# A change to a kernel

A Trainium2 kernel in Tile. Each change is traced through the code before it is run; then its result is given, and at the end why.

## The inputs

From the reference program:

~~~python
D_MODEL = 2048
BATCH = 1
SEQ = 256
DEPTH = 1
POOL_WIDTH = D_MODEL // 2
POOL_WINDOWS = (2, 4, 8, 16)
N_POOL_GROUPS = len(POOL_WINDOWS)
POOL_GROUP = POOL_WIDTH // N_POOL_GROUPS
N_Q_HEADS = 16
N_KV_HEADS = 4
GROUP = N_Q_HEADS // N_KV_HEADS
HEAD_DIM = D_MODEL // N_Q_HEADS
NSA_WIDTH = N_Q_HEADS * HEAD_DIM
KV_WIDTH = N_KV_HEADS * HEAD_DIM
CMP_BLOCK = 32
CMP_STRIDE = 16
CMP_HIDDEN = 2 * HEAD_DIM
SEL_BLOCK = 64
N_SEL = 16
WINDOW = 512
Q_BLOCK = 128
ROPE_THETA = 10000.0
EPS = 1e-6
NEG = -1e30
FORCE = 1e6
N_BRANCHES = 2
IN_SPLITS = (POOL_WIDTH, POOL_WIDTH, NSA_WIDTH, KV_WIDTH, KV_WIDTH, KV_WIDTH, KV_WIDTH,
             KV_WIDTH, KV_WIDTH, NSA_WIDTH, 3 * N_Q_HEADS)
D_IN = sum(IN_SPLITS)
HEAD_DIM_2 = 128
N_HEADS_A = D_MODEL // 256
N_KV_A = max(1, N_HEADS_A // 4)
N_HEADS_B = D_MODEL // 256
GRID_W = 64
NA_ROWS = 8
NA_COLS = 16
ROPE_AXIS_DIM = HEAD_DIM_2 // 2
D_FF = -(-(8 * D_MODEL) // (3 * 256)) * 256
NORM_EPS = 1e-6
def setup_inputs(seed=0):
    out = dict(first_inputs(seed))
    for name, value in second_inputs(seed + 1).items():
        if name != "x":
            out[name + "_2"] = value
    return out
def setup_inputs(seed=0):
    import zlib
    import numpy as np
    out = dict(_drawn_inputs(seed))
    spreads = {}
    factors = {'cmp_pe_k': 8.0,
     'cmp_w1_k': 3.286,
     'cmp_w2_k': 3.148,
     'cmp_pe_v': 7.384,
     'b_merge': 8.0,
     'b_ada_2': 3.214,
     'norm1_w_2': 8.0,
     'q_norm_w_2': 8.0,
     'k_norm_w_2': 8.0,
     'nat_rpb_2': 8.0,
     'norm2_w_2': 3.652}
    for name, (base, spread) in spreads.items():
        noise = np.random.default_rng([zlib.crc32(name.encode()), seed]).standard_normal(out[name].shape)
        drawn = base * np.exp(spread * noise) if base else spread * noise
        out[name] = __import__('jax').numpy.asarray(drawn.astype(out[name].dtype))
    for name, factor in factors.items():
        out[name] = (out[name] * factor).astype(out[name].dtype)
    return out
~~~

## The kernel

This version passes the check below. Parts that the changes do not touch are left out, as marked.

~~~python
from collections import deque
from contextlib import ExitStack
import numpy as np
import concourse.bass as bass
import concourse.tile as tile
from concourse import mybir
from concourse._compat import with_exitstack
F32 = mybir.dt.float32
F32R = mybir.dt.float32r
AF = mybir.ActivationFunctionType
ALU = mybir.AluOpType
AX = mybir.AxisListType
PSUM = bass.MemoryType.PSUM
D = 2048
S = 256
KD = D // 128
# ... lines 17 to 19 left out
SCALE = 128.0 ** -0.5
# ... lines 21 to 34 left out
HI_BUFS = 4
LOOK = HI_BUFS - 1
ST_BUFS = 3
class Job:
    def __init__(self, src, units, width=2048, kind="w"):
        self.src = src
        self.units = units
        self.width = width
        self.kind = kind
        self.before = None
        self.st = None
@with_exitstack
def two_block_kernel(ctx: ExitStack, tc: tile.TileContext, A, out: bass.AP):
    nc = tc.nc
    const = ctx.enter_context(tc.tile_pool(name="const", bufs=1))
    arena = ctx.enter_context(tc.tile_pool(name="arena", bufs=1))
    wts = ctx.enter_context(tc.tile_pool(name="wts", bufs=1))
    work = ctx.enter_context(tc.tile_pool(name="work", bufs=1))
    psum = ctx.enter_context(tc.tile_pool(name="psum", bufs=1, space=PSUM))
    ctx.enter_context(tc.manual_schedule())
    V, ACT, PE, SP = nc.vector, nc.scalar, nc.tensor, nc.sync
    def big(name, dtype=F32, shape=(128, KD, S)):
        return arena.tile(list(shape), dtype, tag="L16", name=name, bufs=7)
    def quarter(name):
        return arena.tile([128, 4, S], F32, tag="S4", name=name, bufs=4)
    def t1(name="t1"):
        return work.tile([128, S], F32, tag="t1", name=name, bufs=5)
    def sml(w, name="sml"):
        return work.tile([128, w], F32, tag="sml", name=name, bufs=16, padded_shape=[128, 16])
    def p_mm(name="mm"):
        return psum.tile([128, 512], F32, tag="mm", name=name, bufs=3)
    def p_sc(name="sc"):
        return psum.tile([128, 512], F32, tag="sc", name=name, bufs=2)
    def p_tp(name="tp"):
        return psum.tile([128, 512], F32, tag="tp", name=name, bufs=2)
    def p_pv(name="pv"):
        return psum.tile([128, 512], F32, tag="pv", name=name, bufs=1)
    def tt(o, a, b, op):
        V.tensor_tensor(o, a, b, op)
    def mul(o, a, b):
        V.tensor_tensor(o, a, b, ALU.mult)
    def add(o, a, b):
        V.tensor_tensor(o, a, b, ALU.add)
# ... lines 78 to 82 left out
    xt = big("xt")
    ACT.dma_start(cols, A["cols"])
    for qd in range(4):
        SP.dma_start(xt[:, 4 * qd:4 * qd + 4], A["xT"][:, 4 * qd:4 * qd + 4])
    ACT.dma_start(tabs, A["tabs"])
    def col(name, i=0, n=1):
        o, _ = COLS[name]
        return cols[:, o + i:o + i + n]
    def tab(name):
        o, w = TABS[name]
        return tabs[:, o:o + w]
    ident = tab("ident")
    ones = const.tile([128, 128], F32, name="ones")
    V.memset(ones, 1.0)
    eps = const.tile([128, 1], F32, name="eps")
    V.memset(eps, EPS)
    mod = const.tile([128, 96], F32, name="mod")
# ... lines 100 to 114 stand in the diff
            if it is not None:
                it[age]()
                if age == len(it) - 1:
                    pipe[age] = None
        while pipe and pipe[-1] is None:
            pipe.pop()
    def drain():
        while bg or items or any(x is not None for x in pipe):
            tick()
    def ws(src, K, order, rhs, post, N=S):
        tiles = [(n, k) for n in order for k in range(K)]
        st = {}
        def unit(part):
            def f(hi, lo):
                for j, (n, k) in enumerate(part):
                    if k == 0:
                        st[n] = p_mm()
                    ps = st[n][:, :N]
                    xh, xl = rhs(n, k)
                    wh, wl = hi[:, j * 128:(j + 1) * 128], lo[:, j * 128:(j + 1) * 128]
                    PE.matmul(ps, wh, xh, start=(k == 0), stop=False)
                    PE.matmul(ps, wh, xl, start=False, stop=False)
                    PE.matmul(ps, wl, xh, start=False, stop=(k == K - 1))
                    if k == K - 1:
                        post(n, st.pop(n)[:, :N])
            return f
        jobs = []
        assert len(tiles) % 16 == 0
        for i in range(0, len(tiles), 16):
            jobs.append(Job(src[i // 16], [unit(tiles[i:i + 8]), unit(tiles[i + 8:i + 16])]))
        return jobs
    def astat(src, N, lhs, post, K=KD, width=2048):
        kc = width // N
        st = {}
        def unit(ks):
            def f(hi, lo):
                for j, k in enumerate(ks):
                    if k == 0:
                        st[0], st[1] = p_mm(), p_mm()
                    xh, xl = lhs(k)
                    wh, wl = hi[:, j * N:(j + 1) * N], lo[:, j * N:(j + 1) * N]
                    for t in range(2):
                        sl = slice(t * 128, (t + 1) * 128)
                        ps = st[t][:, :N]
                        PE.matmul(ps, xh[:, sl], wh, start=(k == 0), stop=False)
                        PE.matmul(ps, xl[:, sl], wh, start=False, stop=False)
                        PE.matmul(ps, xh[:, sl], wl, start=False, stop=(k == K - 1))
                    if k == K - 1:
                        for t in range(2):
                            post(t, st.pop(t)[:, :N])
            return f
        jobs = []
        for i in range(0, K, kc):
            ks = list(range(i, i + kc))
            jobs.append(Job(src[i // kc], [unit(ks[:kc // 2]), unit(ks[kc // 2:])], width=width))
        return jobs
    ada_jobs = deque()
    ada_acc = {}
    def ada_reduce(p):
# ... lines 174 to 185 stand in the diff
            src = A["ada"][_k * 256:(_k + 1) * 256, _p * 1024:(_p + 1) * 1024]
            j = Job(src.rearrange("(a p) n -> p a n", p=128), None, kind="ada")
            j.p, j.k = _p, _k
            ada_jobs.append(j)
    def load(j):
        j.st = wts.tile([128, 2048], F32, tag="stage", name="stage", bufs=ST_BUFS)
        dst = j.st[:, :j.width]
# ... lines 193 to 195 left out
    def split(j, half):
        if j.kind == "ada":
            if j.k == 0:
                ada_reduce(j.p - 1)()
                ada_acc[j.p] = work.tile([128, 1024], F32, tag="ada", name="ada", bufs=1)
            acc = ada_acc[j.p]
            for a in range(2):
                w = j.st[:, a * 1024:(a + 1) * 1024]
                k = 2 * j.k + a
                if k == 0:
                    V.tensor_scalar(acc, w, cact[:, 0:1], None, op0=ALU.mult)
# ... lines 207 to 213 stand in the diff
        lo = wts.tile([128, 1024], F32R, tag="lo", name="lo", bufs=HI_BUFS)[:, :h]
        src = j.st[:, half * h:(half + 1) * h]
        split_to(hi, lo, src)
        return hi, lo
    class Stream:
        def __init__(self):
            self.jobs = []
            self.units = []
# ... lines 222 to 224 left out
            self.hl = {}
        def add(self, jobs):
            for j in jobs:
                i = len(self.jobs)
                self.jobs.append(j)
                if j.kind == "ada":
                    self.units.append((i, 0, True))
                else:
                    self.units += [(i, 0, False), (i, 1, True)]
        def start_loads(self):
            while self.n_load < min(ST_BUFS, len(self.jobs)):
                load(self.jobs[self.n_load])
                self.n_load += 1
        def split_one(self):
            if self.n_split >= len(self.units):
                return
            i, half, last = self.units[self.n_split]
            j = self.jobs[i]
            self.hl[self.n_split] = split(j, half)
            self.n_split += 1
            if last and self.n_load < len(self.jobs):
                nj = self.jobs[self.n_load]
                load(nj)
                self.n_load += 1
        def weight_units(self, a, b):
            return sum(1 for u in range(a, b) if self.jobs[self.units[u][0]].kind == "w")
        def step(self):
            u = self.n_mm
            i, half, last = self.units[u]
            j = self.jobs[i]
            while self.n_split < len(self.units) and self.weight_units(u, self.n_split) < HI_BUFS:
                self.split_one()
            hl = self.hl.pop(u)
            self.n_mm += 1
            if j.kind == "ada":
                return
            if half == 0 and j.before is not None:
                j.before()
            j.units[half](*hl)
            if last:
                tick()
        def run(self, upto=None):
            end = len(self.units) if upto is None else upto
            while self.n_mm < end:
                self.step()
    stream = Stream()
    def rope(ps, dst, cos, sin):
        a, b = t1("rs"), t1("rc")
        mul(a[0:64], ps[64:128], sin[64:128])
        mul(a[64:128], ps[0:64], sin[0:64])
        mul(b, ps, cos)
        add(dst, a, b)
    def sums(acc, m):
        ps = p_pv("sums")
        for j in range(m):
            for t in range(2):
                PE.matmul(ps[:, 2 * j + t:2 * j + t + 1], acc[:, j, t * 128:(t + 1) * 128],
                          ones[:, 0:1], start=True, stop=True)
        return ps
    def rstd_of(src, n):
        r = sml(n, "rstd")
        ACT.activation(r, src, AF.Sqrt, bias=eps, scale=1.0 / D)
        V.reciprocal(r, r)
        return r
    def spread(rcol, name):
        dg = t1("dg")
        for t in range(2):
            V.tensor_scalar(dg[:, t * 128:(t + 1) * 128], ident, rcol[:, t:t + 1], None, op0=ALU.mult)
        ps = p_pv("spread")
        PE.matmul(ps[:, :S], ones, dg, start=True, stop=True)
# ... lines 295 to 304 stand in the diff
    W2 = pool_a[:, 2720:2720 + 544].rearrange("p (n t) -> p n t", n=2)
    pooled = big("pooled", F32R, (128, 2, 8, S))
    graw = big("graw", F32, (128, 8, S))
    nc.gpsimd.memset(pool_a, 0.0)
    def post_up(n, ps):
        mul(U[:, n, 16:], ps, R["bc"])
        if n % 2 == 1:
            g = n // 2
            cur, w = U[:, n - 1:n + 1], 1
            for nxt in (W1, W2, W1, W2)[:g + 1]:
                add(nxt[:, :, 16:], cur[:, :, 16:], cur[:, :, 16 - w:272 - w])
# ... lines 316 to 334 left out
    gm = {}
# ... lines 336 to 338 left out
        ACT.activation(b, a, AF.Sigmoid, bias=col("b_merge", n))
        gm[n] = b
    def post_po(n, ps):
        mul(R["part"][:, n], ps, gm.pop(n))
    def alloc_kv():
        kv = big("kv", F32, (128, 4, 1024))
        R["ks"] = kv[:, 0].rearrange("p (h t) -> p h t", h=4)
        R["kw"] = kv[:, 1].rearrange("p (h t) -> p h t", h=4)
        R["vs"] = kv[:, 2].rearrange("p (t n) -> p t n", t=2)
        R["vw"] = kv[:, 3].rearrange("p (t n) -> p t n", t=2)
        R["kraw"] = quarter("kraw")
        R["vraw"] = quarter("vraw")
        R["w2c"] = quarter("w2c")[:, 0:2].rearrange("p a (b e) -> p (a b) e", e=128)
        SP.dma_start(R["w2c"], A["w2c"])
# ... lines 353 to 358 stand in the diff
                add(kbf[:, a * 16:(a + 1) * 16, h, :],
                    rv[:, h, a:a + 15, :].rearrange("p n b -> p b n"),
# ... lines 361 to 367 stand in the diff
            if n == 3:
                R["kbk"] = kb_build(R["kraw"], col("pe_k", 0, 32))
        elif n < 8:
            mul(R["vraw"][:, n - 4], ps, R["bc"])
        elif n < 12:
            rope(ps, R["ks"][:, n - 8], tab("cos"), tab("sin"))
        else:
            rope(ps, R["kw"][:, n - 12], tab("cos"), tab("sin"))
    def post_v(dst):
        def f(t, ps):
# ... lines 378 to 386 stand in the diff
    vrep = const.tile([128, 4, 128], F32, name="vrep")
    def cmp_jobs(src, c, key):
        st = {}
        def unit(ls):
# ... lines 391 to 413 stand in the diff
            PE.matmul(ps[:, :64], R["w2c"][:, f2], hdn[:, 0, f2].rearrange("p h n -> p (h n)"),
                      start=(f2 == 0), stop=(f2 == 1))
        p4 = ps[:, :64].rearrange("p (h n) -> p h n", h=4)
        a, b = t1("kca"), t1("kcb")
        a4, b4 = (x[:, :64].rearrange("p (h n) -> p h n", h=4) for x in (a, b))
        cs = col("cosc", 0, 16)[:, None, :].to_broadcast([128, 4, 16])
        sn = col("sinc", 0, 16)[:, None, :].to_broadcast([128, 4, 16])
        mul(a4[0:64], p4[64:128], sn[64:128])
        mul(a4[64:128], p4[0:64], sn[0:64])
        mul(b4, p4, cs)
        add(kcT, a4, b4)
    def cmp_v():
        hrep = quarter("hrep").rearrange("p (f g) (r c) -> p f (g r) c", f=2, c=128)
        for f2 in range(2):
# ... lines 428 to 430 left out
        ps = p_pv("vc")
# ... lines 432 to 450 left out
    def push_group(g):
        pc = {}
        def c_s():
# ... lines 454 to 468 left out
        def c_n():
            e = pc["e"]
            s = sml(8, "smc")
            V.tensor_reduce(s, e, axis=AX.X, op=ALU.add)
            V.reciprocal(s, s)
            mul(s.rearrange("p (t h) -> p t h", t=2), s.rearrange("p (t h) -> p t h", t=2),
                gates[:, :, g * 4:g * 4 + 4, 0])
            mul(e, e, s[:, :, None].to_broadcast([128, 8, 16]))
            m1 = col("cm01", 0, 32).rearrange("p (t n) -> p t n", t=2)
            for t in range(2):
                mul(e[:, t * 4:t * 4 + 4], e[:, t * 4:t * 4 + 4],
                    m1[:, t][:, None, :].to_broadcast([128, 4, 16]))
        def c_t():
            tp = p_tp("tpc")
# ... lines 483 to 492 stand in the diff
        st = {}
        def s():
            sc = p_sc().rearrange("p (b k) -> p b k", b=2)
            q = qT[g][:, hh, t * 128:(t + 1) * 128]
            for b, kk in enumerate(("ks", "kw")):
                PE.matmul(sc[:, b, :n], q, R[kk][:, g, :n], start=True, stop=True)
            sm = work.tile([128, 2, S], F32, tag="sm", name="sm", bufs=2)
            add(sm[:, :, :n], sc[:, :, :n],
                tab("causal")[:, S - n:][:, None, :].to_broadcast([128, 2, n]))
            mx = sml(2, "mx")
            V.tensor_reduce(mx, sm[:, :, :n], axis=AX.X, op=ALU.max)
            V.tensor_scalar(mx, mx, -SCALE, None, op0=ALU.mult)
# ... lines 505 to 509 left out
        def nrm():
            sm, ss = st["sm"], st["ss"]
            V.reciprocal(ss, ss)
            mul(ss, ss, gates[:, t, h, 1:3])
            for b in range(2):
                ACT.activation(sm[:, b, :n], sm[:, b, :n], AF.Copy, scale=ss[:, b:b + 1])
        def tr():
            tp = p_tp().rearrange("p (b k) -> p b k", b=4)
            nb = 2 * (t + 1)
            for b in range(2):
                for kt in range(t + 1):
                    PE.transpose(tp[:, b * (t + 1) + kt], st["sm"][:, b, kt * 128:(kt + 1) * 128], ident)
# ... lines 522 to 532 stand in the diff
                              start=False, stop=(b == 1 and kt == t))
            of = t1("of")[:, :128]
            sl = slice(t * 128, (t + 1) * 128)
            mul(of, o, sg[g][:, hh, sl])
            if "o_hi" not in R:
                R["o_hi"], R["o_lo"] = big("o_hi", F32R), big("o_lo", F32R)
            split_to(R["o_hi"][:, h, sl], R["o_lo"][:, h, sl], of)
        return [s, nrm, tr, pv]
    def post_m1(n, ps):
        if n == 0:
            R["gm1"] = big("gm1")
        mul(R["gm1"][:, n], ps, R["bc"])
# ... lines 545 to 547 left out
        b = work.tile([128, S], F32, tag="gm", name="gm", bufs=3)
# ... lines 549 to 552 left out
    def load_xres():
# ... lines 554 to 556 left out
        R["acc"] = work.tile([128, 2, S], F32, tag="pT", name="acc", bufs=1)
    def sq_acc(n, x, scaled):
        acc = R["acc"]
        dst = acc if n == 0 else work.tile([128, 2, S], F32, tag="sm", name="sq", bufs=2)
# ... lines 561 to 569 left out
    up_gp = ws(A["wp"], KD, range(8), rhs_h, post_up) + ws(A["wp"][8:], KD, range(8), rhs_h, post_gp)
# ... lines 571 to 573 left out
    mix = ws(A["wmix"], 2, range(8), rhs_mix, post_mix)
    mix[0].before = alloc_y
    def rhs_y(n, k):
        return R["y"][:, 0, k], R["y"][:, 1, k]
    m0 = ws(A["wm0"], KD, range(16), rhs_h, post_m0)
    po = ws(A["wpo"], 8, range(16), rhs_y, post_po)
    mpo = []
    for i in range(8):
        mpo += [m0[2 * i], m0[2 * i + 1], po[i]]
# ... lines 583 to 596 stand in the diff
    for g in range(1, 4):
        qgm += qg[8 * g:8 * g + 8] + m1[2 * g - 2:2 * g]
    qgm += m1[6:]
    def rhs_o(n, k):
        return R["o_hi"][:, k], R["o_lo"][:, k]
    def rhs_m(n, k):
        return R["m_hi"][:, k], R["m_lo"][:, k]
    no = ws(A["wno"], KD, range(16), rhs_o, post_no)
    no[0].before = drain
    wo = ws(A["wo"], KD, range(16), rhs_m, post_wo)
    wo[0].before = load_xres
    def mixed(jobs, every, n_max):
        res, n = [], 0
        for i, j in enumerate(jobs):
            res.append(j)
            if (i + 1) % every == 0 and n < n_max and ada_jobs:
                res.append(ada_jobs.popleft())
                n += 1
# ... lines 615 to 712 stand in the diff
        kr = work.tile([128, S], F32, tag="gm", name="kr", bufs=3)
        rope(ps, kr, R["cos2k"], R["sin2k"])
        def f():
            p = p_pv("kms")
            PE.matmul(p[:, :S], ones, sqk, start=True, stop=True)
# ... lines 718 to 769 stand in the diff
            mx, ss = sml(2, "mx"), sml(2, "ss")
            if which == "a":
                V.tensor_reduce(mx, sc, axis=AX.X, op=ALU.max)
                mul(mx, mx, nscq[:, h])
# ... lines 774 to 780 stand in the diff
                src = sm
            for t in range(2):
                ACT.activation(sm[:, t], src[:, t], AF.Exp, bias=mx[:, t:t + 1],
                               scale=scq[:, h, t:t + 1] if which == "a" else 1.0,
                               accum_out=ss[:, t:t + 1])
            st["sm"], st["ss"] = sm, ss
        def nrm():
            V.reciprocal(st["ss"], st["ss"])
            for t in range(2):
                ACT.activation(st["sm"][:, t], st["sm"][:, t], AF.Copy, scale=st["ss"][:, t:t + 1])
        def tr():
            tp = p_tp().rearrange("p (k q) -> p k q", k=2)
            for kt in range(2):
                for t in range(2):
                    PE.transpose(tp[:, kt, t * 128:(t + 1) * 128],
                                 st["sm"][:, t, kt * 128:(kt + 1) * 128], ident)
            pT = work.tile([128, 2, S], F32, tag="pT", name="pT", bufs=1)
            ACT.activation(pT, tp, AF.Copy)
            st["pT"] = pT
# ... lines 800 to 807 stand in the diff
            dst = R["oa"] if which == "a" else R["ob"]
            split_to(dst[:, 0, h], dst[:, 1, h], o)
        return [s, nrm, tr, pv]
    def post_gate(n, ps):
        b = work.tile([128, S], F32, tag="gm", name="gm", bufs=3)
        ACT.activation(b, ps, AF.Sigmoid)
        gm[n] = b
    def post_oa(n, ps):
        if n == 0:
            R["part"] = big("part2")
        mul(R["part"][:, n], ps, gm.pop(n))
# ... lines 819 to 825 left out
    def post_wo2(n, ps):
        if n == 0:
            R["acc"] = work.tile([128, 2, S], F32, tag="pT", name="acc", bufs=1)
# ... lines 829 to 831 left out
        def f(n, k):
            return R[key][:, 0, k], R[key][:, 1, k]
# ... lines 834 to 836 left out
    qaj = ws(A["wqa"], KD, range(8), rhs_h, post_qa)
    vbj = astat(A["wvb"], 512, lhs_h, post_vb(0)) + astat(A["wvb"][4:], 512, lhs_h, post_vb(1))
    kqj = ws(A["wkqb"], KD, range(16), rhs_h, post_kqb)
    gaj = ws(A["wga"], KD, range(16), rhs_h, post_gate)
    oaj = ws(A["woa"], 8, range(16), rhs_of("oa"), post_oa)
    gbj2 = ws(A["wgb2"], KD, range(16), rhs_h, post_gate)
    obj = ws(A["wob"], 8, range(16), rhs_of("ob"), post_ob)
    wo2 = ws(A["wo2"], KD, range(16), rhs_m, post_wo2)
    jl = kaj + vaj + qaj + vbj + kqj
    for i in range(8):
        jl += [gaj[2 * i], gaj[2 * i + 1], oaj[i]]
    obj[0].before = drain
# ... lines 849 to 868 stand in the diff
        def post_gu(n, ps):
            f, r = divmod(n, 2)
            i = f - n0
            if r == 0:
                if i == 0:
                    hid[p] = (big("f_hi", F32R), big("f_lo", F32R))
                sgt[f] = work.tile([128, S], F32, tag="gm", name="sgt", bufs=3)
                ACT.activation(sgt[f], ps, AF.Silu)
            else:
                b = sgt.pop(f)
                mul(b, ps, b)
                split_to(hid[p][0][:, i], hid[p][1][:, i], b)
        def post_dn(n, ps):
            V.scalar_tensor_tensor(R["x"][:, n], ps, modc(5, n), R["x"][:, n], op0=ALU.mult, op1=ALU.add)
            if p == 2:
                if n == 0:
                    R["acc"] = work.tile([128, 2, S], F32, tag="pT", name="acc", bufs=1)
                sq_acc(n, R["x"][:, n], False)
        def rhs_f(n, k):
            return hid[p][0][:, k], hid[p][1][:, k]
        return (ws(A["wgu"][2 * n0:], KD, range(2 * n0, 2 * (n0 + cnt)), rhs_h, post_gu),
                ws(A["wd"][n0:], cnt, range(16), rhs_f, post_dn))
    fj = []
# ... lines 892 to 902 stand in the diff
    rb = spread(r1, "bc")
    fin = big("fin")
    for k in range(KD):
        V.scalar_tensor_tensor(fin[:, k], R["x"][:, k], col("fin2", k), rb, op0=ALU.mult, op1=ALU.mult)
        if k % 4 == 3:
            SP.dma_start(out[:, k - 3:k + 1], fin[:, k - 3:k + 1])
def _tiles(w, order=None):
    k, n = w.shape[0] // 128, w.shape[1] // 128
    t = w.reshape(k, 128, n, 128).transpose(2, 0, 1, 3)
    if order is not None:
        t = t[order]
    t = t.reshape(n * k // 16, 16, 128, 128).transpose(0, 2, 1, 3)
    return np.ascontiguousarray(t).reshape(n * k // 16, 128, 2048)
def _rows(w, n):
    k = w.shape[0] // 128
    kc = 2048 // n
# ... lines 919 to 923 left out
def _arrays(I):
# ... lines 925 to 975 left out
    rr, cidx = t // 64, t % 64
    cs = np.clip(cidx - 8, 0, 48)
    ok = (cidx[None] >= cs[:, None]) & (cidx[None] < cs[:, None] + 16)
    ir = rr[None] - rr[:, None] + 7
    ic = np.clip(cidx[None] - cidx[:, None] + 15, 0, 30)
    b = np.where(ok[None], a["nat_rpb_2"][0][:, ir, ic], f(NEG))
    r["bias"] = np.ascontiguousarray(b.reshape(8, 2, 128, S).transpose(0, 2, 1, 3))
    w = a["w_in"][0]
    o = np.cumsum([0, 1024, 1024, 2048, 512, 512, 512, 512, 512, 512, 2048, 48])
    u_p, g_p, q, kc, vc, ks, vs, kw, vw, gn, gb = [w[:, o[i]:o[i + 1]] for i in range(11)]
    r["wp"] = _tiles(np.concatenate([u_p, g_p], 1))
    mx = a["pool_mix"][0].reshape(4, 2, 128, 2, 128).transpose(2, 0, 3, 1, 4)
    r["wmix"] = np.ascontiguousarray(mx).reshape(1, 128, 2048)
    r["wm0"] = _tiles(a["w_merge"][0][:, :D])
    r["wm1"] = _tiles(a["w_merge"][0][:, D:])
# ... lines 991 to 997 stand in the diff
    qg = np.stack([q.reshape(D, 4, 512), gn.reshape(D, 4, 512)], 2).reshape(D, 4096)
    r["wqg"] = _tiles(qg)
    r["wno"] = _tiles(a["w_nsa_out"][0])
    r["wo"] = _tiles(a["w_out"][0])
    r["ada"] = a["w_ada_2"][0]
    w = a["w_in_2"][0]
    o = np.cumsum([0, 1024, 256, 256, 1024, 1024, 1024, 2048, 2048])
    qa, ka, va, qb, kb, vb, ga, gb = [w[:, o[i]:o[i + 1]] for i in range(8)]
    def halves(m):
        return m.reshape(D, -1, 128)[:, :, perm].reshape(D, -1)
    r["wka"] = _tiles(halves(ka))
    r["wva"] = _rows(va, 256)
# ... lines 1010 to 1022 left out
def kernel(**inputs):
# ... lines 1024 to 1027 left out
    A = {k: nc.dram_tensor(f"in_{k}", v.shape, mybir.dt.from_np(v.dtype), kind="ExternalInput").ap()
# ... lines 1029 to 1035 left out
~~~

## The check

Each version is built for the chip and then run in the instruction-level simulator with its race detector on. The run must end, and the outputs must be finite and agree with the reference within bounds. A version can fail by a data race, a semaphore race, a deadlock, NaN or inf, wrong values, a read of memory that it has not written, or a refusal by the build. The simulator fills memory that was never written with NaN and refuses most reads of bytes that still belong to an earlier tile. Tile gives a tile its slot at its first write; tiles of one tag take their slots in the order in which the code first writes them, while other ready work may be reordered; a deadlock over slots is found when the kernel is built.

## Change 1, to the kernel above

~~~diff
--- before.py
+++ after.py
@@ -100,15 +100,23 @@
     cact = const.tile([128, 16], F32, name="cact")
     def modc(j, k=None):
         return mod[:, j * 16:(j + 1) * 16] if k is None else mod[:, j * 16 + k:j * 16 + k + 1]
-    bg = deque()
+    bg = []
     pipe = []
     items = deque()
+    clock = [0]
+    def later(fn, wait=1):
+        bg.append((clock[0] + wait, fn))
+    def push_item(stages, wait=2):
+        items.append((clock[0] + wait, stages))
     def tick():
-        if bg:
-            bg.popleft()()
+        clock[0] += 1
+        due = [e for e in bg if e[0] <= clock[0]]
+        for e in due:
+            bg.remove(e)
+            e[1]()
         if not items and not any(x is not None for x in pipe):
             return
-        new = items.popleft() if items else None
+        new = items.popleft()[1] if items and items[0][0] <= clock[0] else None
         pipe.insert(0, new)
         for age in range(len(pipe) - 1, -1, -1):
             it = pipe[age]
@@ -174,12 +182,16 @@
         def f():
             if p not in ada_acc:
                 return
-            ps = p_pv("adap")
-            for i in range(8):
-                PE.matmul(ps[:, i:i + 1], ada_acc[p][:, i * 128:(i + 1) * 128], ones[:, 0:1],
-                          start=True, stop=True)
-            del ada_acc[p]
-            add(mod[:, p * 8:(p + 1) * 8], ps[:, :8], col("b_ada", p * 8, 8))
+            acc = ada_acc.pop(p)
+            for q in range(2):
+                tp = p_tp("adat").rearrange("p (b k) -> p b k", b=4)
+                for i in range(4):
+                    c = (4 * q + i) * 128
+                    PE.transpose(tp[:, i], acc[:, c:c + 128], ident)
+                sm = sml(4, "adas")
+                V.tensor_reduce(sm, tp, axis=AX.X, op=ALU.add)
+                c = p * 8 + q * 4
+                add(mod[:, c:c + 4], sm, col("b_ada", c, 4))
         return f
     for _p in range(12):
         for _k in range(8):
@@ -207,7 +219,7 @@
                 else:
                     V.scalar_tensor_tensor(acc, w, cact[:, k:k + 1], acc, op0=ALU.mult, op1=ALU.add)
             if j.k == 7:
-                bg.append(ada_reduce(j.p))
+                later(ada_reduce(j.p), 3)
             return None
         h = j.width // 2
         hi = wts.tile([128, 1024], F32R, tag="hi", name="hi", bufs=HI_BUFS)[:, :h]
@@ -295,10 +307,10 @@
         bc = work.tile([128, S], F32, tag=name, name=name, bufs=3 if name == "gm" else 1)
         ACT.activation(bc, ps[:, :S], AF.Copy)
         return bc
-    h_hi, h_lo = big("h_hi", F32R), big("h_lo", F32R)
+    R = {}
+    h_hi, h_lo = R["h"] = big("h_hi", F32R), big("h_lo", F32R)
     def rhs_h(n, k):
-        return h_hi[:, k], h_lo[:, k]
-    R = {}
+        return R["h"][0][:, k], R["h"][1][:, k]
     pool_a = big("pool_a", F32, (128, 4096))
     U = pool_a[:, 0:8 * 272].rearrange("p (n t) -> p n t", n=8)
     W1 = pool_a[:, 2176:2176 + 544].rearrange("p (n t) -> p n t", n=2)
@@ -353,6 +365,7 @@
     def kb_build(raw, pe):
         kbf = big("kbf", F32, (128, 4096))[:, :1920].rearrange("p (l h n) -> p l h n", l=32, h=4)
         kb = big("kb", F32R, (128, 2, 2048))
+        nc.gpsimd.memset(kb[:, :, 1920:].bitcast(F32), 0.0)
         rv = raw.rearrange("p h (n b) -> p h n b", b=16)
         for h in range(4):
             for a in range(2):
@@ -361,7 +374,7 @@
                     pe[:, a * 16:(a + 1) * 16, None].to_broadcast([128, 16, 15]))
         fl = kbf.rearrange("p l h n -> p (l h n)")
         split_to(kb[:, 0, :1920], kb[:, 1, :1920], fl)
-        return kb[:, :, :1920].rearrange("p c (l x) -> p c l x", l=32)
+        return kb
     def post_kv(n, ps):
         if n < 4:
             mul(R["kraw"][:, n], ps, R["bc"])
@@ -378,9 +391,16 @@
             ACT.activation(R[dst][:, t], ps, AF.Copy, scale=R["rcol"][:, t:t + 1])
         return f
     gates = const.tile([128, 2, 16, 3], F32, name="gates")
-    def post_gb(t, ps):
-        ACT.activation(gates[:, t], ps.rearrange("p (h c) -> p h c", c=3), AF.Sigmoid,
-                       scale=R["rcol"][:, t:t + 1])
+    def post_gb(n, ps):
+        gt = t1("gt")
+        ACT.activation(gt, ps, AF.Copy)
+        def f():
+            tp = p_tp("gtt").rearrange("p (b k) -> p b k", b=4)
+            for t in range(2):
+                PE.transpose(tp[:, t], gt[:, t * 128:(t + 1) * 128], ident)
+                ACT.activation(gates[:, t], tp[:, t, :48].rearrange("p (h c) -> p h c", c=3),
+                               AF.Sigmoid, scale=R["rcol"][:, t:t + 1])
+        later(f, 1)
     hdn = const.tile([128, 2, 2, 4, 16], F32, name="hdn")
     nc.gpsimd.memset(hdn, 0.0)
     kcT = const.tile([128, 4, 16], F32, name="kcT")
@@ -391,23 +411,28 @@
             def f(hi, lo):
                 kb = R[key]
                 for j, l in enumerate(ls):
-                    for f2 in range(2):
-                        if l == 0:
-                            st[f2] = p_mm()
-                        ps = st[f2][:, :60]
-                        sl = slice(j * 256 + f2 * 128, j * 256 + f2 * 128 + 128)
-                        PE.matmul(ps, hi[:, sl], kb[:, 0, l], start=(l == 0), stop=False)
-                        PE.matmul(ps, hi[:, sl], kb[:, 1, l], start=False, stop=False)
-                        PE.matmul(ps, lo[:, sl], kb[:, 0, l], start=False, stop=(l == 31))
-                        if l == 31:
-                            ACT.activation(hdn[:, c, f2, :, 0:15],
-                                           st.pop(f2)[:, :60].rearrange("p (h n) -> p h n", h=4),
-                                           AF.Silu)
+                    if l == 0:
+                        st[0] = p_mm()
+                    ps = st[0][:, :S]
+                    kh, kl = kb[:, 0, l * 60:l * 60 + 128], kb[:, 1, l * 60:l * 60 + 128]
+                    wh, wl = hi[:, j * S:(j + 1) * S], lo[:, j * S:(j + 1) * S]
+                    PE.matmul(ps, kh, wh, start=(l == 0), stop=False)
+                    PE.matmul(ps, kl, wh, start=False, stop=False)
+                    PE.matmul(ps, kh, wl, start=False, stop=(l == 31))
                 if ls[-1] == 31:
-                    bg.append(cmp_k if c == 0 else cmp_v)
+                    ht = t1("ht")
+                    ACT.activation(ht, st.pop(0)[:, :S], AF.Silu)
+                    later(lambda: cmp_t(c, ht), 1)
             return f
         return [Job(src[i], [unit(range(8 * i, 8 * i + 4)), unit(range(8 * i + 4, 8 * i + 8))])
                 for i in range(4)]
+    def cmp_t(c, ht):
+        tp = p_tp("hdt").rearrange("p (f k) -> p f k", f=4)
+        for f2 in range(2):
+            PE.transpose(tp[:, f2], ht[:, f2 * 128:(f2 + 1) * 128], ident)
+            V.tensor_copy(hdn[:, c, f2, :, 0:15],
+                          tp[:, f2, 0:60].rearrange("p (h n) -> p h n", h=4))
+        later(cmp_k if c == 0 else cmp_v, 1)
     def cmp_k():
         ps = p_pv("kc")
         for f2 in range(2):
@@ -483,10 +508,10 @@
             PE.transpose(tp[:, :128], pc["e"].rearrange("p a n -> p (a n)"), ident)
             pc["T"] = work.tile([128, 128], F32, tag="pcT", name="pcT", bufs=2)
             ACT.activation(pc["T"], tp[:, :128], AF.Copy)
-        items.append([c_s, c_n, c_t])
+        push_item([c_s, c_n, c_t])
         for hh in range(4):
             for t in range(2):
-                items.append(item1(g, hh, t, pc))
+                push_item(item1(g, hh, t, pc))
     def item1(g, hh, t, pc):
         h = g * 4 + hh
         n = 128 * (t + 1)
@@ -522,11 +547,12 @@
             pT = work.tile([128, 4, 128], F32, tag="pT", name="pT", bufs=1)
             ACT.activation(pT[:, :nb], tp[:, :nb], AF.Copy)
             st["pT"] = pT
-        def pv():
             pcm = work.tile([128, 128], F32, tag="pcm", name="pcm", bufs=1)
             V.tensor_scalar(pcm, pc["T"], col("rowmask", t * 4 + hh), None, op0=ALU.mult)
+            st["pcm"] = pcm
+        def pv():
             o = p_pv()[:, :128]
-            PE.matmul(o, vrep[:, g], pcm, start=True, stop=False)
+            PE.matmul(o, vrep[:, g], st["pcm"], start=True, stop=False)
             for b, vv in enumerate(("vs", "vw")):
                 for kt in range(t + 1):
                     PE.matmul(o, R[vv][:, kt, g * 128:(g + 1) * 128], st["pT"][:, b * (t + 1) + kt],
@@ -583,14 +609,14 @@
     kvj = ws(A["wkv"], KD, range(16), rhs_h, post_kv)
     kvj[0].before = alloc_kv
     def lhs_h(k):
-        return h_hi[:, k], h_lo[:, k]
+        return rhs_h(0, k)
     vj = astat(A["wv"], 512, lhs_h, post_v("vs")) + astat(A["wv"][4:], 512, lhs_h, post_v("vw"))
-    gbj = astat([A["wgb"]], 48, lhs_h, post_gb, width=768)
+    gbj = ws(A["wgb"], KD, range(1), rhs_h, post_gb)
     ckj = cmp_jobs(A["wc"], 0, "kbk")
     cvj = cmp_jobs(A["wc"][4:], 1, "kbv")
     def build_kbv():
         R["kbv"] = kb_build(R["vraw"], col("pe_v", 0, 32))
-    ckj[1].before = build_kbv
+    gbj[0].before = build_kbv
     qg = ws(A["wqg"], KD, range(32), rhs_h, post_qg)
     m1 = ws(A["wm1"], KD, range(16), rhs_h, post_m1)
     qgm = qg[:8]
@@ -615,98 +641,64 @@
         return res
     first = up_gp[:4]
     stream.add(first)
-    stream.add(mixed(up_gp[4:] + mix + mpo + kvj + ckj + vj + gbj + cvj, 2, 34))
+    kc = kvj[:8]
+    for i in range(4):
+        kc += [kvj[8 + i], ckj[i]]
+    kc += vj[:4] + gbj
+    for i in range(4):
+        kc += [kvj[12 + i], cvj[i]]
+    kc += vj[4:]
+    stream.add(up_gp[4:8])
+    stream.add(mixed(up_gp[8:] + mix + mpo + kc, 2, 34))
     stream.add(mixed(qgm, 8, 3))
     stream.add(mixed(no + wo, 2, 11))
-    stream.start_loads()
-    def xsplit(k):
-        ACT.activation(h_hi[:, k], xt[:, k], AF.Copy, scale=col("norm_w", k))
-        V.scalar_tensor_tensor(h_lo[:, k], xt[:, k], col("norm_w", k), h_hi[:, k].bitcast(F32),
-                               op0=ALU.mult, op1=ALU.subtract)
-    for k in range(8):
-        xsplit(k)
-    stream.split_one()
-    for k in range(8, 16):
-        xsplit(k)
-    stream.split_one()
-    stream.split_one()
-    sq = big("sq")
-    for qd in range(4):
-        s4 = slice(4 * qd, 4 * qd + 4)
-        ACT.activation(sq[:, s4], xt[:, s4], AF.Square)
-    add(sq[:, 0:8], sq[:, 0:8], sq[:, 8:16])
-    add(sq[:, 0:4], sq[:, 0:4], sq[:, 4:8])
-    add(sq[:, 0:2], sq[:, 0:2], sq[:, 2:4])
-    add(sq[:, 0:1], sq[:, 0:1], sq[:, 1:2])
-    held = []
-    def held_post(post):
-        def f(n, ps):
-            held.append((post, n, ps))
-        return f
-    hold = {"on": True}
-    _pu = post_up
-    first_jobs = ws(A["wp"], KD, range(2), rhs_h, held_post(post_up))
-    for j, fj in zip(first[:2], first_jobs):
-        j.units = fj.units
-    stream.step()
-    stream.step()
-    ps = sums(sq, 1)
-    rc = rstd_of(ps[:, 0:2], 2)
-    R["rcol"] = const.tile([128, 2], F32, name="rcol1")
-    V.tensor_copy(R["rcol"], rc)
-    stream.step()
-    stream.step()
-    R["bc"] = spread(R["rcol"], "bc")
-    for nm in ("cos", "sin"):
-        mul(tab(nm), tab(nm), R["bc"])
-    ACT.activation(cact, col("c", 0, 16), AF.Silu)
-    for post, n, p in held:
-        post(n, p)
-    stream.run()
-    drain()
     a1 = const.tile([128, 16], F32, name="a1")
     af = const.tile([128, 16], F32, name="af")
-    R2 = {}
-    V.scalar_tensor_tensor(a1, modc(1), 1.0, col("norm1", 0, 16), op0=ALU.add, op1=ALU.mult)
-    mul(af, a1, col("fin_w", 0, 16))
-    h_hi, h_lo = big("h_hi2", F32R), big("h_lo2", F32R)
-    ps = sums(R["acc"], 2)
-    r1 = rstd_of(ps[:, 0:2], 2)
-    rr = sml(2, "rr")
-    mul(rr, r1, r1)
-    mul(rr, rr, ps[:, 2:4])
-    r2 = rstd_of(rr, 2)
-    mul(rr, r1, r2)
-    rrb = spread(rr, "bc")
-    r1b = spread(r1, "gm")
-    def hsplit(k, x, acol, bc, sh):
-        t = t1("hx")
-        V.scalar_tensor_tensor(t, x, acol, bc, op0=ALU.mult, op1=ALU.mult)
-        ACT.activation(h_hi[:, k], t, AF.Identity, bias=sh)
-        V.scalar_tensor_tensor(h_lo[:, k], t, sh, h_hi[:, k].bitcast(F32), op0=ALU.add, op1=ALU.subtract)
-    for k in range(KD):
-        hsplit(k, R["x"][:, k], af[:, k:k + 1], rrb, modc(0, k))
-    for nm, w in (("k", "kn"), ("q", "qn")):
-        for c in ("cos2", "sin2"):
-            R[c + nm] = tab(c if nm == "q" else c[:3])
-            ACT.activation(R[c + nm], tab(c), AF.Copy, scale=col(w))
-    def xb_step(k):
-        def f():
-            V.scalar_tensor_tensor(R["x"][:, k], R["x"][:, k], col("fin_w", k), r1b,
-                                   op0=ALU.mult, op1=ALU.mult)
-        return f
-    for k in range(KD):
-        bg.append(xb_step(k))
-    a_t = big("a_t", F32, (128, 4096))
-    qa = a_t[:, 0:2048].rearrange("p (h t) -> p h t", h=8)
-    ka = a_t[:, 2048:2560].rearrange("p (h t) -> p h t", h=2)
-    va = a_t[:, 2560:3072].rearrange("p (t n) -> p t n", t=2)
-    kvb = big("kvb", F32, (128, 4096))
-    kb = kvb[:, 0:2048].rearrange("p (h t) -> p h t", h=8)
-    vb = kvb[:, 2048:4096].rearrange("p (t n) -> p t n", t=2)
     ms = const.tile([128, 8, 2], F32, name="ms")
     scq = const.tile([128, 8, 2], F32, name="scq")
     nscq = const.tile([128, 8, 2], F32, name="nscq")
+    B = {}
+    def hsplit(k, x, acol, bc, sh):
+        hh, hl = R["h"]
+        t = t1("hx")
+        V.scalar_tensor_tensor(t, x, acol, bc, op0=ALU.mult, op1=ALU.mult)
+        ACT.activation(hh[:, k], t, AF.Identity, bias=sh)
+        V.scalar_tensor_tensor(hl[:, k], t, sh, hh[:, k].bitcast(F32), op0=ALU.add, op1=ALU.subtract)
+    def start_block2():
+        drain()
+        V.scalar_tensor_tensor(a1, modc(1), 1.0, col("norm1", 0, 16), op0=ALU.add, op1=ALU.mult)
+        mul(af, a1, col("fin_w", 0, 16))
+        R["h"] = big("h_hi2", F32R), big("h_lo2", F32R)
+        ps = sums(R["acc"], 2)
+        r1 = rstd_of(ps[:, 0:2], 2)
+        rr = sml(2, "rr")
+        mul(rr, r1, r1)
+        mul(rr, rr, ps[:, 2:4])
+        r2 = rstd_of(rr, 2)
+        mul(rr, r1, r2)
+        rrb = spread(rr, "bc")
+        for k in range(KD):
+            hsplit(k, R["x"][:, k], af[:, k:k + 1], rrb, modc(0, k))
+        r1b = spread(r1, "gm")
+        for nm, w in (("k", "kn"), ("q", "qn")):
+            for c in ("cos2", "sin2"):
+                R[c + nm] = tab(c if nm == "q" else c[:3])
+                ACT.activation(R[c + nm], tab(c), AF.Copy, scale=col(w))
+        def xb_step(k):
+            def f():
+                V.scalar_tensor_tensor(R["x"][:, k], R["x"][:, k], col("fin_w", k), r1b,
+                                       op0=ALU.mult, op1=ALU.mult)
+            return f
+        for k in range(KD):
+            later(xb_step(k), 2 + k)
+        a_t = big("a_t", F32, (128, 4096))
+        B["qa"] = a_t[:, 0:2048].rearrange("p (h t) -> p h t", h=8)
+        B["ka"] = a_t[:, 2048:2560].rearrange("p (h t) -> p h t", h=2)
+        B["va"] = a_t[:, 2560:3072].rearrange("p (t n) -> p t n", t=2)
+        kvb = big("kvb", F32, (128, 4096))
+        B["kb"] = kvb[:, 0:2048].rearrange("p (h t) -> p h t", h=8)
+        B["vb"] = kvb[:, 2048:4096].rearrange("p (t n) -> p t n", t=2)
+        R["oa"] = big("oa", F32R, (128, 2, 8, S))
     def post_ka(n, ps):
         sqk = t1("sqk")
         ACT.activation(sqk, ps, AF.Square)
@@ -718,52 +710,50 @@
             r = t1("rk")
             ACT.activation(r, p[:, :S], AF.Sqrt, bias=eps, scale=1.0 / 128)
             V.reciprocal(r, r)
-            mul(ka[:, n], kr, r)
-        bg.appendleft(f)
+            mul(B["ka"][:, n], kr, r)
+        later(f)
     def post_va(t, ps):
-        ACT.activation(va[:, t], ps, AF.Copy)
+        ACT.activation(B["va"][:, t], ps, AF.Copy)
     def post_qa(n, ps):
         sqq = t1("sqq")
         ACT.activation(sqq, ps, AF.Square)
-        rope(ps, qa[:, n], R["cos2q"], R["sin2q"])
+        rope(ps, B["qa"][:, n], R["cos2q"], R["sin2q"])
         def f():
-            p = p_pv("qms")
+            p = p_tp("qms").rearrange("p (b k) -> p b k", b=4)
             for t in range(2):
-                PE.matmul(p[:, t:t + 1], sqq[:, t * 128:(t + 1) * 128], ones[:, 0:1],
-                          start=True, stop=True)
-            V.tensor_copy(ms[:, n], p[:, 0:2])
+                PE.transpose(p[:, t], sqq[:, t * 128:(t + 1) * 128], ident)
+            V.tensor_reduce(ms[:, n], p[:, 0:2], axis=AX.X, op=ALU.add)
             if n == 7:
                 ACT.activation(ms, ms, AF.Sqrt, bias=eps, scale=1.0 / 128)
                 V.reciprocal(ms, ms)
                 V.tensor_scalar(scq, ms, SCALE, None, op0=ALU.mult)
                 V.tensor_scalar(nscq, ms, -SCALE, None, op0=ALU.mult)
                 for h in range(8):
-                    items.append(item2(h, "a"))
-        bg.appendleft(f)
+                    push_item(item2(h, "a"))
+        later(f)
     def post_vb(j):
         def f(t, ps):
-            ACT.activation(vb[:, t, j * 512:(j + 1) * 512], ps, AF.Copy)
+            ACT.activation(B["vb"][:, t, j * 512:(j + 1) * 512], ps, AF.Copy)
         return f
     qb = {}
     def post_kqb(n, ps):
         h, r = divmod(n, 2)
         if r == 0:
-            ACT.activation(kb[:, h], ps, AF.Copy)
+            ACT.activation(B["kb"][:, h], ps, AF.Copy)
             if h % 4 == 0:
                 qb[h // 4] = quarter("qb")
             bt = work.tile([128, 2, S], F32, tag="bias", name="bias", bufs=1)
             SP.dma_start(bt, A["bias"][h])
-            R2["bias", h] = bt
+            B["bias", h] = bt
         else:
             ACT.activation(qb[h // 4][:, h % 4], ps, AF.Copy)
-            items.append(item2(h, "b"))
-    R["oa"] = big("oa", F32R, (128, 2, 8, S))
+            push_item(item2(h, "b"))
     def item2(h, which):
         st = {}
         def s():
             sc = p_sc().rearrange("p (t k) -> p t k", t=2)
-            q = qa[:, h] if which == "a" else qb[h // 4][:, h % 4]
-            k = ka[:, h // 4] if which == "a" else kb[:, h]
+            q = B["qa"][:, h] if which == "a" else qb[h // 4][:, h % 4]
+            k = B["ka"][:, h // 4] if which == "a" else B["kb"][:, h]
             for t in range(2):
                 PE.matmul(sc[:, t], q[:, t * 128:(t + 1) * 128], k, start=True, stop=True)
             sm = work.tile([128, 2, S], F32, tag="sm", name="sm", bufs=2)
@@ -774,7 +764,7 @@
                 src = sc
             else:
                 V.scalar_tensor_tensor(sm.rearrange("p t k -> p (t k)"), sc.rearrange("p t k -> p (t k)"),
-                                       SCALE, R2["bias", h].rearrange("p t k -> p (t k)"),
+                                       SCALE, B["bias", h].rearrange("p t k -> p (t k)"),
                                        op0=ALU.mult, op1=ALU.add)
                 V.tensor_reduce(mx, sm, axis=AX.X, op=ALU.max)
                 V.tensor_scalar(mx, mx, -1.0, None, op0=ALU.mult)
@@ -800,8 +790,8 @@
         def pv():
             o = p_pv()[:, :S]
             for kt in range(2):
-                v = va[:, kt, (h // 4) * 128:(h // 4) * 128 + 128] if which == "a" else \
-                    vb[:, kt, h * 128:(h + 1) * 128]
+                v = B["va"][:, kt, (h // 4) * 128:(h // 4) * 128 + 128] if which == "a" else \
+                    B["vb"][:, kt, h * 128:(h + 1) * 128]
                 PE.matmul(o, v, st["pT"][:, kt], start=(kt == 0), stop=(kt == 1))
             if which == "b" and "ob" not in R:
                 R["ob"] = big("ob", F32R, (128, 2, 8, S))
@@ -849,20 +839,17 @@
     for i in range(8):
         jl += [gbj2[2 * i], gbj2[2 * i + 1], obj[i]]
     jl += wo2
-    s2 = Stream()
-    stream = s2
-    s2.add(mixed(jl, 2, 48))
-    s2.start_loads()
-    s2.run()
-    drain()
+    jl[0].before = start_block2
+    stream.add(mixed(jl, 2, 60))
     a2 = const.tile([128, 16], F32, name="a2")
-    V.scalar_tensor_tensor(a2, modc(4), 1.0, col("norm2", 0, 16), op0=ALU.add, op1=ALU.mult)
-    h_hi, h_lo = big("h_hi3", F32R), big("h_lo3", F32R)
-    ps = sums(R["acc"], 1)
-    r1 = rstd_of(ps[:, 0:2], 2)
-    rb = spread(r1, "bc")
-    for k in range(KD):
-        hsplit(k, R["x"][:, k], a2[:, k:k + 1], rb, modc(3, k))
+    def start_ffn():
+        drain()
+        V.scalar_tensor_tensor(a2, modc(4), 1.0, col("norm2", 0, 16), op0=ALU.add, op1=ALU.mult)
+        R["h"] = big("h_hi3", F32R), big("h_lo3", F32R)
+        ps = sums(R["acc"], 1)
+        rb = spread(rstd_of(ps[:, 0:2], 2), "bc")
+        for k in range(KD):
+            hsplit(k, R["x"][:, k], a2[:, k:k + 1], rb, modc(3, k))
     hid = {}
     sgt = {}
     def make_ff(p, n0, cnt):
@@ -892,11 +879,54 @@
     for p, (n0, cnt) in enumerate(FF_PARTS):
         gu, dn = make_ff(p, n0, cnt)
         fj += gu + dn
-    s3 = Stream()
-    s3.add(fj)
+    fj[0].before = start_ffn
+    stream.add(fj)
     assert not ada_jobs
-    s3.start_loads()
-    s3.run()
+    stream.start_loads()
+    def xsplit(k):
+        ACT.activation(h_hi[:, k], xt[:, k], AF.Copy, scale=col("norm_w", k))
+        V.scalar_tensor_tensor(h_lo[:, k], xt[:, k], col("norm_w", k), h_hi[:, k].bitcast(F32),
+                               op0=ALU.mult, op1=ALU.subtract)
+    for k in range(8):
+        xsplit(k)
+    stream.split_one()
+    for k in range(8, 16):
+        xsplit(k)
+    stream.split_one()
+    stream.split_one()
+    sq = big("sq")
+    for qd in range(4):
+        s4 = slice(4 * qd, 4 * qd + 4)
+        ACT.activation(sq[:, s4], xt[:, s4], AF.Square)
+    add(sq[:, 0:8], sq[:, 0:8], sq[:, 8:16])
+    add(sq[:, 0:4], sq[:, 0:4], sq[:, 4:8])
+    add(sq[:, 0:2], sq[:, 0:2], sq[:, 2:4])
+    add(sq[:, 0:1], sq[:, 0:1], sq[:, 1:2])
+    held = []
+    def held_post(post):
+        def f(n, ps):
+            held.append((post, n, ps))
+        return f
+    hold = {"on": True}
+    _pu = post_up
+    first_jobs = ws(A["wp"], KD, range(2), rhs_h, held_post(post_up))
+    for j, fj in zip(first[:2], first_jobs):
+        j.units = fj.units
+    stream.step()
+    stream.step()
+    ps = sums(sq, 1)
+    rc = rstd_of(ps[:, 0:2], 2)
+    R["rcol"] = const.tile([128, 2], F32, name="rcol1")
+    V.tensor_copy(R["rcol"], rc)
+    stream.step()
+    stream.step()
+    R["bc"] = spread(R["rcol"], "bc")
+    for nm in ("cos", "sin"):
+        mul(tab(nm), tab(nm), R["bc"])
+    ACT.activation(cact, col("c", 0, 16), AF.Silu)
+    for post, n, p in held:
+        post(n, p)
+    stream.run()
     drain()
     ps = sums(R["acc"], 1)
     r1 = rstd_of(ps[:, 0:2], 2)
@@ -991,7 +1021,7 @@
     r["wpo"] = _tiles(a["w_pool_out"][0])
     r["wkv"] = _tiles(np.concatenate([kc, vc, ks, kw], 1))
     r["wv"] = np.concatenate([_rows(vs, 512), _rows(vw, 512)])
-    r["wgb"] = np.ascontiguousarray(gb.reshape(KD, 128, 48).transpose(1, 0, 2)).reshape(128, 768)
+    r["wgb"] = _tiles(np.concatenate([gb, np.zeros((D, 80), f)], 1))
     def cmpw(v):
         return v.reshape(4, 8, 128, 256).transpose(0, 2, 1, 3).reshape(4, 128, 2048)
     r["wc"] = np.concatenate([cmpw(a["cmp_w1_k"][0]), cmpw(a["cmp_w1_v"][0])])
~~~

### Trace

**Step 1. Hunks in order.**
- `bg` becomes a list of (due, fn) and items get a due clock. `later` waits 1, `push_item` waits 2.
- `ada_reduce`: eight ones-matmuls in `pv` become 2×4 transposes in `tp`, then a V reduce through `sml`.
- `ada_reduce` is deferred by 3 ticks.
- `rhs_h` reads `R["h"]` at call time.
- `kb_build`: gpsimd memset of columns 1920:2048; the whole `kb` is returned.
- `post_gb`: output transposed through `t1` and `tp`.
- `cmp_jobs`: `kb` is now stationary, one `mm` tile, then `cmp_t`.
- `push_item` in `push_group`; `pcm` moves from `pv` to `tr`.
- `gbj` uses `ws`; `build_kbv` moves to `gbj[0]`.
- Jobs are reordered into `kc`, and one Stream spans all blocks, with `start_block2` and `start_ffn` as `before` hooks.
- `post_qa` squares are summed by transpose; tiles live in `B`; bias items go through `push_item`.
- `wgb` is padded to 128 columns.

**Step 2. Clock.** `step` runs `j.units[half]`, then `if last: tick()`. A `later(fn, 1)` at clock c is due at c+1, which is the tick straight after. `due` is a snapshot, so `cmp_t`'s own `later(cmp_k, 1)` runs one tick on. `drain` ends because each pass does `clock[0] += 1` and every due time is finite.

**Step 3. ada_reduce.** acc is [128,1024]. For q=1, i=3, c=(4+3)·128=896, so the slice is 896:1024. tp is [128,4,128] fp32 = 2 KiB, one bank. The X reduce gives [128,4], added to `col("b_ada", c, 4)` and written to `mod[:, p*8+4 : p*8+8]`. These are the column sums that the ones-matmul made. `pop` comes first, so the deferred call returns at `if p not in ada_acc`. `ident` comes from the early `tabs` DMA.

**Step 4. Is the ada count still 96, and in time?** `up_gp[8:]` 8 + mix 1 + mpo 24 + kc 33 = 66, giving 33. qgm has 48 jobs, every 8, cap 3, giving 36. no+wo has 32, cap 11, giving 47. jl: 2+2+8+8+16+24+24+16 = 100 gives 50 places for the 49 left, so `assert not ada_jobs` holds. `start_block2` needs modc(0) and modc(1), that is p=0..3, or 32 jobs; 47 precede it. `start_ffn` needs p up to 11; the last ada stands after jl job 98, is split before fj[0], and `drain()` runs its reduction. `cact` is written after four steps. At u=3 splits reach unit 6, while the first ada unit is beyond 16.

**Step 5. kb.** The largest slice is l=31: 1860:1988, inside 2048. Columns 0:1920 come from `split_to` and 1920:2048 from the memset, so no NaN is read. Output rows 0..59 are (h n); rows 60..127 are finite leftovers, never copied. `wh` at j=3 is 768:1024. `tp[:, f2, 0:60]` has hidden units on partitions and fits `hdn[:, c, f2, :, 0:15]`. The memset writes SBUF, which GpSimd can reach. It writes an F32 view of an F32R tile used by a matmul; zero is exact in either, and whether the builder demands an F32R producer is not stated by the Trainium skill. That remains a residual risk.

**Step 6. mm slots.** cmp holds one accumulator from ckj[0] to ckj[3], while each kvj[9..11] takes one and frees it. Three slots suffice when any free one can be taken, as `L16` already requires with `h_hi` outliving later tiles. `astat` holds two, and `vj[:4]` and `vj[4:]` each run with no cmp group open. Each tile is a whole bank, so no `first_mm` clears another open group.

**Step 7. kv order.** `kbk` is built in kvj[3]'s post, before ckj[0]. `vraw` is complete at kvj[7], before `build_kbv`. kbk's last reads in ckj[3] are also before that. `cmp_v` falls due during `vj[4:]`, before qg.

**Step 8. Gates.** `_tiles` of (2048,128) gives (1,128,2048); `ws` indexes `src[0]`. PSUM rows are gate columns and the free axis is tokens; after the transpose, tokens are partitions, matching `rcol[:, t:t+1]`. Is ACT reading half 0 while PE writes half 1 of the same bank? These are accesses to one tile, and Tile serializes a same-bank pair of two engines.

**Step 9. pcm.** One buffer. A tick runs the oldest age first: `pv` of item i, then `tr` of item i+1. The write follows the read. `pc["T"]` is made by `c_t` one tick before the first item's `tr`.

**Step 10. Bias, one buffer.** Let ticks count from block 2. qa n=7 is job 12; a-items are due at 14 and pop at 14..21. kqb n=0 is job 21 and issues bias 0. n=1 is job 22, clock 21, so item b0 is due at 23; tick 22 does not pop it. Job 23 posts n=2: a new `bias` tile and `SP.dma_start(bt, A["bias"][1])` are coded before tick 23 runs `s`, which reads bias 0. So the new tile's first write is coded ahead of the old tile's last read, with `bufs=1`. Is this a deadlock? The DMA on SP must hold until V's `scalar_tensor_tensor` on bias 0 ends. That V instruction needs `sc` from PE, from `kb[:, 0]` and qb, and bias 0, which landed from job 21; none depends on bias 1 or on any SP load issued after it. Other ready work may proceed, so the wait has no cycle. SP loads behind it stall only briefly. Later trips (h=3: DMA of bias 4 at job 29, read of bias 3 at tick 29) repeat the shape, and bias 7 has no successor. It would fail only if the builder held V and PE behind SP's blocked slot in strict code order; the `manual_schedule` rule is not printed.

**Step 11. Block 2.** `start_block2` sets `R["h"]`, `B[...]` and `oa` before jl[0]'s matmuls evaluate `rhs_h`. x is read by all `hsplit` calls before `xb_step`, whose last due is tick 17; wo2 comes far later. `gm` has 3 slots: r1b plus two `kr`, each read in the same job's tick; the sigmoid gates start at job 37. The L16 tally reaches x, two h, a_t, kvb, oa, ob = 7; part2 at job 39 takes a_t's place, whose last read is tick 24.

**Step 12. NSA delay.** Group 0 items pop at 9..17, with the last `pv` about tick 20. Group 2's q posts start at job 19 and its gates at 23. The allocation lines of qT and sg are left out, so their slots are not judged. `no[0].before = drain` empties the rest before o is read.

**Step 13. qms.** Transposes of both sqq halves fill p[:,0:2]; the reduce gives [128,2] for `ms[:, n]`, with the n=7 chain after it on tracked operands.

**Step 14. Weighing.** No certain fault stands. The riskiest new access is the single bias buffer, closed by `s` not depending on the blocked `SP.dma_start(bt, A["bias"][h])`. Behind it is the F32 memset into `kb`. The forecast is a pass, with a slot deadlock as the chief alternative.

Verdict before the run: it passes the check (chance of passing: 64 in 100).

### Result

The version passed the check.

## Why change 1 passed

A near version deadlocked:

~~~text
DeadlockException: Deadlock detected!
Tile mm_4104 (needed by I-4105, InstMatmult from kernel.py::143) is waiting for a slot of tag 'mm' (without tag= or offset=, a tile's tag is its name) of pool 'psum' (bufs=3); all of that tag's slots are held by mm_3838, mm_3839, mm_4069.
Tile hi_4133 (needed by I-4135, InstActivation from kernel.py::79) is waiting for a slot of tag 'hi' (without tag= or offset=, a tile's tag is its name) of pool 'wts' (bufs=4); all of that tag's slots are held by hi_4029, hi_4063, hi_4082, hi_4098.
[cut]
~~~

From that version to this one:

~~~diff
--- before.py
+++ after.py
@@ -645,8 +645,8 @@
     for i in range(4):
         kc += [kvj[8 + i], ckj[i]]
-    kc += vj[:2] + gbj
+    kc += vj[:4] + gbj
     for i in range(4):
         kc += [kvj[12 + i], cvj[i]]
-    kc += vj[2:]
+    kc += vj[4:]
     stream.add(up_gp[4:8])
     stream.add(mixed(up_gp[8:] + mix + mpo + kc, 2, 34))
~~~

The rule comes from the code and the message: `p_mm` gives tag `mm` `bufs=3`, and a slot returns only after the accumulator's last reader.

An `astat` group spans four jobs (`width=2048`, `N=512`, so four k per job, K=16). It holds two tiles, `st[0], st[1] = p_mm(), p_mm()`, until k=15. A `cmp_jobs` group also spans four jobs and holds one tile until l=31. Each `kvj` job takes one more.

The passing order `kc += vj[:4] + gbj` finishes the `vs` group before `cvj[0]` opens. `kc += vj[4:]` opens the `vw` group after `cvj[3]` has closed. The peak in the interleaved loops is therefore one cmp tile plus one kv tile.

The near version used `vj[:2] + gbj`, leaving `vs` half done. Two of its tiles, plus `cvj[0]`'s one, fill all three slots when `kvj[13]` asks for a fourth. The jobs that would free the pair, in `vj[2:]`, come later in the code.

The message fits: `mm_3838, mm_3839` are likely the astat pair, `mm_4069` the cmp tile and `mm_4104` the tile of `kvj[13]`. Counting printed lines puts kernel.py::143 at the first matmul of `ws`. The `hi` wait is likely a consequence, since splits run ahead of the stalled matmuls.

On a chip. No chip run of this version is shown, and a pass in the simulator leaves that open.

The trace in hindsight. Step 6 decided it: "`vj[:4]` and `vj[4:]` each run with no cmp group open" is the condition the near version broke. Step 14 nevertheless ranked the bias buffer first and did not carry the `mm` count forward.

One sentence of step 4 is off, without effect on its verdict: `start_ffn` itself reads only modc(3) and modc(4), that is p=6..9, and p=10 and 11 are modc(5), read later in `post_dn`. The recount agrees: 66 jobs give 33 ada places, then 36 and 47, leaving 49 for 50 places; kb's last slice ends at 1988; item b0 is due at 23.

Step 12 leaned on left-out lines. So did the two `kaj` jobs in step 4 and the place of x in step 11's L16 tally.

The pass settles, for the builder and simulator only, the doubts over the F32 memset into `kb` and the single `bias` slot.

To carry over. When jobs that keep PSUM accumulators open across several jobs are reordered, count the tiles open at each job against the tag's `bufs`, with those of any group left half done included.
